# A change to a kernel

A Trainium2 kernel in raw Bass. Each change is traced through the code before it is run; then its result is given, and at the end why.

## The inputs

From the reference program:

~~~python
D_MODEL = 1024
BATCH = 1
SEQ = 256
DEPTH = 1
ATT_HEADS = 16
ATT_KV_HEADS = 2
ATT_HEAD_DIM = 64
WINDOW = 128
ROPE_DIM = ATT_HEAD_DIM // 4
ROPE_THETA = 500000.0
ML_HEADS = 8
ML_QK_DIM = 64
ML_V_DIM = 128
ML_CHUNK = 64
GATE_CAP = 15.0
PEER_HEADS = 8
PEER_KEY_DIM = 128
N_KEYS = 128
N_EXPERTS = N_KEYS * N_KEYS
PEER_TOPK = 16
PEER_TOKEN_BLOCK = 128
EPS = 1e-6
ATT_Q_W = ATT_HEADS * ATT_HEAD_DIM
ATT_KV_W = ATT_KV_HEADS * ATT_HEAD_DIM
ML_QK_W = ML_HEADS * ML_QK_DIM
ML_V_W = ML_HEADS * ML_V_DIM
IN_SPLITS = (ATT_Q_W, ATT_KV_W, ATT_KV_W, ML_QK_W, ML_QK_W, ML_V_W, ML_HEADS, ML_HEADS, ML_V_W, D_MODEL, D_MODEL)
IN_WIDTH = ATT_Q_W + 2 * ATT_KV_W + 2 * ML_QK_W + 2 * ML_V_W + 2 * ML_HEADS + 2 * D_MODEL
SB_HEADS = 8
SB_HEAD_DIM = 64
SB_WIDTH = SB_HEADS * SB_HEAD_DIM
Q_BLOCK = 128
HG_HEADS = 4
HG_KEY_DIM = 128
HG_VAL_DIM = 128
HG_KEY_WIDTH = HG_HEADS * HG_KEY_DIM
HG_WIDTH = HG_HEADS * HG_VAL_DIM
HG_CHUNK = 64
MIX_WIDTH = SB_WIDTH + HG_WIDTH
def setup_inputs(seed=0):
    out = dict(first_inputs(seed))
    for name, value in second_inputs(seed + 1).items():
        if name != "x":
            out[name + "_2"] = value
    return out
def setup_inputs(seed=0):
    import zlib
    import numpy as np
    out = dict(_drawn_inputs(seed))
    spreads = {}
    factors = {'ml_i_bias': 8.0,
     'q_norm_gain': 6.15,
     'k_norm_gain': 6.124,
     'attn_sinks': 28.399,
     'ml_out_norm_gain': 3.222,
     'norm1_g_2': 4.511,
     'q_norm_g_2': 25.824,
     'k_norm_g_2': 27.954,
     'lb_table_2': 3.214,
     'hg_norm_g_2': 8.0,
     'norm2_g_2': 13.508}
    for name, (base, spread) in spreads.items():
        noise = np.random.default_rng([zlib.crc32(name.encode()), seed]).standard_normal(out[name].shape)
        drawn = base * np.exp(spread * noise) if base else spread * noise
        out[name] = __import__('jax').numpy.asarray(drawn.astype(out[name].dtype))
    for name, factor in factors.items():
        out[name] = (out[name] * factor).astype(out[name].dtype)
    return out
~~~

## The kernel

This version passes the check below. Parts that the changes do not touch are left out, as marked.

~~~python
from contextlib import ExitStack
import numpy as np
import concourse.bass as bass
from concourse import mybir
F32 = mybir.dt.float32
R32 = mybir.dt.float32r
U32 = mybir.dt.uint32
I32 = mybir.dt.int32
ALU = mybir.AluOpType
ACT = mybir.ActivationFunctionType
AX = mybir.AxisListType.X
P = 128
S = 256
NB = S // P
D = 1024
KT = D // P
EPS = 1e-6
NEG = -1e30
AH, AKV, AD = 16, 2, 64
ROPE = AD // 4
RH = ROPE // 2
ROPE_THETA = 500000.0
MH, MQ, MV = 8, 64, 128
CAP = 15.0
# ... lines 25 to 28 left out
AK0 = AQ0 + AH * AD
AV0 = AK0 + AKV * AD
MQ0 = AV0 + AKV * AD
MK0 = MQ0 + MH * MQ
MV0 = MK0 + MH * MQ
MI0 = MV0 + MH * MV
MF0 = MI0 + MH
MO0 = MF0 + MH
# ... lines 37 to 39 left out
SH, SD = 8, 64
HH, HK, HV = 4, 128, 128
# ... lines 42 to 48 stand in the diff
W2N = 3 * SBW + 2 * HH * HK + 2 * HGW + 2 * D
CW = 512
LB = 3
# ... lines 52 to 54 left out
LOG_EXP = "natural_log_exp_and_others"
HALF = CW // 2
SLOTS = 2
# ... lines 58 to 67 left out
def build(nc, a, out):
    ctx = ExitStack()
    with ctx:
        def sb(name, shape, dt=F32):
            return ctx.enter_context(nc.sbuf_tensor(name, shape, dt))
        made = {}
        def sem(name):
# ... lines 75 to 81 stand in the diff
        w_hi = sb("w_hi", [P, 2, KT, HALF], R32)
        w_lo = sb("w_lo", [P, 2, KT, HALF], R32)
# ... lines 84 to 86 left out
        hT_lo = sb("hT_lo", [P, KT, S], R32)
        hT_hi = sb("hT_hi", [P, KT, S], R32)
# ... lines 89 to 91 left out
        ps = ctx.enter_context(nc.psum_tensor("ps", [P, 8, 512], F32))
        class Area:
            def __init__(self, at=0):
                self.at = at
            def take(self, *shape, dt=F32):
                n = int(np.prod(shape))
                v = (arena_r if dt == R32 else arena)[:, self.at:self.at + n]
                self.at += n
                assert self.at <= 23808, self.at
                if dt not in (F32, R32):
                    v = v.bitcast(dt)
                if len(shape) > 1:
                    names = "abcdef"[:len(shape)]
                    v = v.rearrange(f"p ({' '.join(names)}) -> p {' '.join(names)}",
                                    **{k: s for k, s in zip(names[1:], shape[1:])})
                return v
        ident = sb("ident", [P, P])
# ... lines 109 to 112 left out
            restart64 = shared.enter_context(nc.sbuf_tensor("restart64", [P, HH * S], F32))
# ... lines 114 to 120 stand in the diff
        freq = sb("freq", [P, RH])
# ... lines 122 to 126 left out
        p1 = one.take(NB, AH * AD + 2 * AKV * AD + 2 * MH)
        at_gates = one.at
        sga = one.take(KT, S)
        sgm = one.take(KT, S)
        mo = one.take(NB, MH * MV)
# ... lines 132 to 136 left out
        at_q = one.at
        qT = one.take(KT, S)
        kT = one.take(AKV, S)
        at_att = one.at
# ... lines 141 to 143 left out
        wl = one.take(MH, 3, P)
        at_kd = one.at
        kd = one.take(NB, 2 * AKV * AD)
# ... lines 147 to 154 stand in the diff
        hmT_hi = Area(at_mq).take(KT, S, dt=R32)
        hmT_lo = Area(at_mva).take(KT, S, dt=R32)
        mixT_hi = Area(at_att).take(KT, S, dt=R32)
        mixT_lo = Area(at_att + KT * S).take(KT, S, dt=R32)
        def probs_of(k):
            b, _, n = ATT_GROUPS[k]
# ... lines 161 to 163 left out
        two = Area()
# ... lines 165 to 232 left out
        eps_col = sb("eps_col", [P, 1])
        sbgain = sb("sbgain", [P, 2])
        hgain = sb("hgain", [P, 1])
        lbt = sb("lbt", [P, 2, HH])
        lbs = sb("lbs", [P, 5, HH])
        hst2 = sb("hst2", [P, 3, NB, 2 * SH])
# ... lines 239 to 245 stand in the diff
        aT = sb("aT", [P, NB, MH])
        em = sb("em", [P, NB, MH])
        rows = sb("rows", [MH, 6, S])
        den = sb("den", [P, 4, NB, MH])
# ... lines 250 to 260 left out
        w1 = wview(a["w_in"])
        chunks = []
        halves = []
        def add_split(name, *views):
            for g in range(len(views)):
                halves.append((len(chunks), g))
# ... lines 267 to 273 stand in the diff
        NW1 = len(chunks)
        for nm in ("w_branch_attn", "w_branch_mlstm", "w_out"):
            for c in range(2):
                add_columns(nm, wview(a[nm]), c * CW)
        NML = NW1 + 2
# ... lines 279 to 286 left out
        for nm, c in w2_order:
# ... lines 288 to 290 left out
        for nm, t in (("branch_sb", 0), ("branch_hg", KU)):
# ... lines 292 to 306 left out
        unit = {half: 2 * u for u, half in enumerate(halves)}
# ... lines 308 to 310 left out
        FLAT = ("down", "branch_sb", "branch_hg")
# ... lines 312 to 315 left out
        for n, (nm, views) in enumerate(chunks):
            for g in range(len(views)):
                per_slot[n % SLOTS, g] = per_slot.get((n % SLOTS, g), 0) + 16
                loads[n, g] = per_slot[n % SLOTS, g]
# ... lines 320 to 363 stand in the diff
        REST0 = 14
# ... lines 365 to 377 left out
        def _(sp):
            for b in range(NB):
                sp.dma_start(xres[:, b, :], a["x"][b * P:(b + 1) * P, :]).then_inc(sem(f"x_loaded{b}"), 16)
            for n, (nm, views) in enumerate(chunks):
# ... lines 382 to 392 left out
                for g, v in enumerate(views):
                    m = n - SLOTS
                    if m >= 0:
                        for half in ((g,) if len(chunks[m][1]) == 2 else (0,)):
                            sp.wait_ge(sem("lo_ready"), unit[m, half] + 2)
                    if nm == "down":
                        to = raw_half(n, g).rearrange("p (r t) c -> p r (t c)", r=2)
                    elif nm in FLAT:
                        to = raw_half(n, g).rearrange("p t c -> p (t c)").rearrange("p (t c) -> p t c", c=CW)
                    else:
                        to = raw_half(n, g)[:, :, 0:v.shape[2]]
                    if n in (0, NPEER) and g == 0:
# ... lines 405 to 410 stand in the diff
                    sp.wait_ge(sem("x5_ready"), 2 * b + e + 1)
                    sp.dma_start(out[b * P:(b + 1) * P, es], xres[:, b, es]).then_inc(sem("stored"), 16)
            sp.wait_ge(sem("stored"), NB * 2 * 16)
        @block.gpsimd
        def _(pool):
            step = [0]
            def link(ins):
                step[0] += 1
                ins.then_inc(sem("pool_step"), 1)
                pool.wait_ge(sem("pool_step"), step[0])
# ... lines 421 to 477 left out
            for g in range(NB * PH):
                if g % PR == 0:
                    pool.wait_ge(sem("routed"), g // PR + 1)
                for k in range(TOPK):
                    if g:
                        pool.wait_ge(sem("row_free"), (g - 1) * TOPK + k + 1)
                    elif k == ARENA_ROWS:
                        pool.wait_ge(sem("unit_used"), unit[NPEER - 1, 1] + 2)
# ... lines 486 to 489 left out
                lower_parts(pool, n, g)
# ... lines 491 to 500 stand in the diff
                for u, ts, cols in split_units(n, g):
# ... lines 502 to 521 stand in the diff
            for b in range(NB):
                for t in range(KT):
                    if t % (KT // 2) == 0:
                        pe.wait_ge(sem("xn_ready"), 2 * b + t // (KT // 2) + 1)
                    ins = pe.transpose(ps[:, t // 2, (t % 2) * S + b * P:(t % 2) * S + (b + 1) * P], xn1[:, b, t * P:(t + 1) * P], ident[:])
# ... lines 527 to 537 stand in the diff
                ins.then_inc(sem("qk_turned"), 1)
            def attend(k):
# ... lines 540 to 549 left out
                    ins.then_inc(sem("att_done"), 1)
# ... lines 551 to 560 left out
                    ins.then_inc(sem("probs_turned"), 1)
                if k < NATT:
# ... lines 563 to 565 left out
                        pe.wait_ge(sem("qkT_ready"), NB)
# ... lines 567 to 569 left out
                    for i in range(n):
                        h = h0 + i
                        r = slice((h % 2) * AD, (h % 2 + 1) * AD)
                        ins = pe.matmul(ps[:, 4 + i % 2, (i // 2) * nk:(i // 2 + 1) * nk], qT[r, h // 2, b * P:(b + 1) * P],
                                        kT[r, h // (AH // AKV), 0:nk], start=True, stop=True)
# ... lines 575 to 581 stand in the diff
                                        start=True, stop=True)
                ins.then_inc(sem("gates_turned"), 1)
            def spread(_):
# ... lines 585 to 624 left out
                        ins.then_inc(sem("in_turned"), 1)
            def turn_x2(i):
                pe.wait_ge(sem("x2_ready"), i + 1)
                for t in (2 * i, 2 * i + 1):
                    for b in range(NB):
# ... lines 630 to 642 stand in the diff
                for what, k in after1[i]:
# ... lines 644 to 676 left out
                        ins.then_inc(sem("in_turned"), 1)
# ... lines 678 to 797 left out
                ins.then_inc(sem("in_turned"), 1)
# ... lines 799 to 840 left out
                        pe.wait_ge(sem("in_low"), LOW_X4 + 2)
# ... lines 842 to 848 left out
        def _(act):
            step = [0]
            def link(ins):
                step[0] += 1
# ... lines 853 to 861 stand in the diff
                act.wait_ge(sem(f"x_loaded{b}"), 16)
                link(act.activation(xn1[:, b, :], xres[:, b, :], ACT.Square, accum_out=ss[:, b:b + 1]))
                link(act.activation(ms[:, b:b + 1], ss[:, b:b + 1], ACT.Ln, scale=1.0 / D, bias=eps_col[:, 0:1]))
                act.activation(rr[:, b:b + 1], ms[:, b:b + 1], ACT.Exp, scale=-0.5).then_inc(sem("r_ready"), 1)
            upper_parts(act, 0, 0)
            act.wait_ge(sem("gain_loaded"), 16)
# ... lines 868 to 892 stand in the diff
                    ins = act.activation(mva[:, :, 4 * c + 2 * g:4 * c + 2 * g + 2, 0:MV], bank.rearrange("p (b h v) -> p b h v", b=NB, v=MV), ACT.Copy)
# ... lines 894 to 903 stand in the diff
                ins.then_inc(sem("p1_evac"), 1)
# ... lines 905 to 920 stand in the diff
                if 2 <= k < NATT + 2:
                    act.wait_ge(sem("probs_turned"), k - 1)
# ... lines 923 to 925 left out
                if k >= 3:
                    b, h0, n = ATT_GROUPS[k - 3]
                    act.activation(attT_hi[:, h0 // 2:(h0 + n) // 2, b * P:(b + 1) * P],
                                   ps[:, 3, 0:n * AD].rearrange("p (a b) -> p a b", b=P), ACT.Copy).then_inc(sem("att_hi"), 1)
                if k < NATT:
# ... lines 931 to 933 left out
                    for i in range(n):
# ... lines 935 to 943 stand in the diff
            def gate_rows(_):
                act.wait_ge(sem("gates_turned"), 1)
                act.activation(rows[:, 0:2, :], ps[0:MH, 3, :].rearrange("p (a b) -> p a b", a=2), ACT.Copy).then_inc(sem("rows_gates"), 1)
            def row_exp(_):
                act.wait_ge(sem("m_rows"), 1)
                act.activation(rows[:, 5, :], rows[:, 5, :], ACT.Exp, scale=-1.0).then_inc(sem("rows_ready"), 1)
            def spread(part):
                if part == 0:
                    act.wait_ge(sem("m_spread"), 1)
                    act.activation(aT[:], ps[:, 3, 0:NB * MH].rearrange("p (a b) -> p a b", a=NB), ACT.Copy)
# ... lines 954 to 961 stand in the diff
                    act.wait_ge(sem("num_done"), h + 1)
                    bank = ps[:, 6 + h % 2, 0:2 * (MV + 1)].rearrange("p (a b) -> p a b", a=2)
                    act.activation(hraw[:, :, h, :], bank, ACT.Copy)
                    for b in range(NB):
# ... lines 966 to 1005 stand in the diff
            def upper_x2(i):
                act.wait_ge(sem("in_turned"), TURNED_X2 + i + 1)
                for t in (2 * i, 2 * i + 1):
                    act.activation(hT_hi[:, t, :], ps[:, 4 + i, (t % 2) * S:(t % 2 + 1) * S], ACT.Copy, scale=gcol[:, 1, t:t + 1]).then_inc(sem("in_hi"), 1)
            def squares_x2(i):
                act.wait_ge(sem("x2_ready"), i + 1)
                for b in range(NB):
                    act.activation(sqx[:, b, i, :], xres[:, b, i * HALF:(i + 1) * HALF], ACT.Square, accum_out=ssq[:, b, i:i + 1]).then_inc(sem("x_sq"), 1)
# ... lines 1014 to 1079 left out
                act.wait_ge(sem("in_turned"), TURNED_X3 + 4 * b + t // 2 + 1)
                bs = slice(b * P, (b + 1) * P)
                act.activation(hT_hi[:, t, bs], ps[:, t // 2, (t % 2) * S + b * P:(t % 2) * S + (b + 1) * P], ACT.Copy,
                               scale=gcol[:, 2, t:t + 1]).then_inc(sem("in_hi"), 1)
# ... lines 1084 to 1221 left out
                act.wait_ge(sem("in_turned"), TURNED_X4 + i + 1)
                for t in (2 * i, 2 * i + 1):
                    act.activation(hT_hi[:, t, :], ps[:, 4 + i, (t % 2) * S:(t % 2 + 1) * S], ACT.Copy, scale=gcol[:, 3, t:t + 1]).then_inc(sem("in_hi"), 1)
# ... lines 1225 to 1270 left out
        def _(dve):
            step = [0]
            def link(ins):
                step[0] += 1
                ins.then_inc(sem("dve_step"), 1)
                dve.wait_ge(sem("dve_step"), step[0])
            for b in range(NB):
                dve.wait_ge(sem("r_ready"), b + 1)
                for c in range(2):
                    dve.tensor_scalar(xn1[:, b, c * CW:(c + 1) * CW], xres[:, b, c * CW:(c + 1) * CW], rr[:, b:b + 1], None,
                                      ALU.mult).then_inc(sem("xn_ready"), 1)
            for t in range(KT):
# ... lines 1283 to 1289 stand in the diff
            flat = [ang[:, k, :, :].rearrange("p a b -> p (a b)") for k in range(4)]
# ... lines 1291 to 1295 left out
            link(dve.tensor_scalar(flat[2], flat[1], np.pi, -2 * np.pi, ALU.is_gt, ALU.mult))
# ... lines 1297 to 1352 stand in the diff
                m3 = mask_band[:, 1 - b:2, :].rearrange("p a b -> p (a b)").unsqueeze(1)
                x, a_ = probs_of(k), am[:, k % 3, :, :]
                dve.wait_ge(sem("scores"), k + 1)
                if k >= 3:
                    dve.wait_ge(sem("probs_turned"), k - 2)
# ... lines 1358 to 1389 left out
                dve.wait_ge(sem("wl_ready"), h + 1)
# ... lines 1391 to 1402 left out
            dve.tensor_tensor(den[:, 3, :, :], den[:, 2, :, :], ssn[:], ALU.mult).then_inc(sem("hm_var"), 1)
            dve.wait_ge(sem("hm_root"), 1)
# ... lines 1405 to 1410 left out
                ins.then_inc(sem("hm_tok"), 1)
# ... lines 1412 to 1426 stand in the diff
                t = slice(2 * k, 2 * k + 2)
                dve.tensor_tensor(mixT_lo[:, t, :], ps[:, 4 + k, :].rearrange("p (a b) -> p a b", a=2),
                                  mixT_hi[:, t, :].bitcast(F32), ALU.subtract).then_inc(sem("mixed"), 1)
            for k, (n, g) in enumerate(halves_of(NML, NO1)):
                t = slice(2 * k, 2 * k + 2)
                bank = ps[:, 4 + k, :].rearrange("p (a b) -> p a b", a=2)
                dve.wait_ge(sem("unit_used"), unit[n, g] + 2)
# ... lines 1434 to 1444 left out
                    dve.wait_ge(sem("in_hi"), HI_X2 + 2 * i + 2)
                    dve.scalar_tensor_tensor(out=hT_lo[:, t, :], in0=ps[:, 4 + i, (t % 2) * S:(t % 2 + 1) * S], scalar=gcol[:, 1, t:t + 1],
                                             in1=hT_hi[:, t, :].bitcast(F32), op0=ALU.mult, op1=ALU.subtract).then_inc(sem("in_low"), 1)
# ... lines 1448 to 1552 left out
                dve.wait_ge(sem("in_hi"), HI_X3 + KT * b + t // 2 * 2 + 2)
# ... lines 1554 to 1566 left out
                lower_x3(1, t).then_inc(sem("in_low"), 1)
# ... lines 1568 to 1630 left out
            def take(k):
                dve.wait_ge(sem("level_done"), k + 1)
                if k == NLEV:
                    ins = dve.tensor_copy(ATx, ps[:, 6, :].rearrange("p (h t) -> p h t", h=HH))
                else:
                    m = ident[:] if k == 0 else lev_mask[:, k - 1, :]
                    for b in range(NB):
                        ins = dve.copy_predicated(AT[:, b, :, :], m.bitcast(U32).unsqueeze(1).broadcast_to([P, HH, P]),
                                                  ps[:, 6 + b, :].rearrange("p (h t) -> p h t", h=HH))
                ins.then_inc(sem("level_taken"), 1)
                dve.wait_ge(sem("level_taken"), k + 1)
# ... lines 1642 to 1713 left out
                    dve.wait_ge(sem("in_hi"), HI_X4 + 2 * i + 2)
                    dve.scalar_tensor_tensor(out=hT_lo[:, t, :], in0=ps[:, 4 + i, (t % 2) * S:(t % 2 + 1) * S], scalar=gcol[:, 3, t:t + 1],
                                             in1=hT_hi[:, t, :].bitcast(F32), op0=ALU.mult, op1=ALU.subtract).then_inc(sem("in_low"), 1)
# ... lines 1717 to 1746 left out
def lay_out(inp):
    c = np.ascontiguousarray
    f = lambda k: np.asarray(inp[k])
    col = lambda v: v.reshape(KT, P).T
    rep = lambda v: np.broadcast_to(v, (P,) + v.shape)
    return {
# ... lines 1753 to 1755 left out
        "w_branch_mlstm": c(f("w_branch_mlstm")[0]),
# ... lines 1757 to 1763 stand in the diff
        "freq": c(rep(inv_freq())),
# ... lines 1765 to 1774 left out
        "sbgain": c(np.stack([np.tile(f(k)[0], 2) for k in ("q_norm_g_2", "k_norm_g_2")], 1)),
# ... lines 1776 to 1788 left out
~~~

## The check

Each version is built for the chip and then run in the instruction-level simulator with its race detector on. The run must end, and the outputs must be finite and agree with the reference within bounds. A version can fail by a data race, a semaphore race, a deadlock, NaN or inf, wrong values, a read of memory that it has not written, or a refusal by the build. The simulator fills memory that was never written with NaN and refuses most reads of bytes that still belong to an earlier tile. The race detector takes semaphore waits and drains, with what follows from them, as order. Queue order serves between TensorE's matmuls and transposes, except in the row-tile case below; on another engine it does not order a compute instruction's write after an earlier compute instruction's read, whatever the distance. It also counts as data races, when nothing orders them, two engines on one PSUM bank and 32-partition quadrant, reads included; two matmuls from different row tiles of one tiling mode into one bank and quadrant; and two Pool instructions in which different Q7 cores both read or both write the same 16 partitions, the cores being counted from each operand's start partition. A wait on an engine's compute instruction covers its earlier compute instructions. Most reads of SBUF or PSUM bytes last written under another tensor's name are refused, padding included.

## Change 1, to the kernel above

~~~diff
--- before.py
+++ after.py
@@ -42,7 +42,7 @@
 LEVELS = (1, 2, 4, 8, 16, 32, 64, 128)
 ATT_GROUPS = ((0, 0, 8), (0, 8, 8), (1, 0, 4), (1, 4, 4), (1, 8, 4), (1, 12, 4))
 NATT = len(ATT_GROUPS)
-ABANK = (3, 2, 0, 1)
+ABANK = (3, 1, 2, 0)
 SBW = SH * SD
 HGW = HH * HV
 FF = -(-8 * D // (3 * 256)) * 256
@@ -75,7 +75,7 @@
             if name not in made:
                 made[name] = ctx.enter_context(nc.semaphore(name))
             return made[name]
-        NSMALL = 9
+        NSMALL = 8
         with ExitStack() as shared:
             rows_w = shared.enter_context(nc.sbuf_tensor("rows_w", [P, 8, 2 * D], F32))
         ring = sb("ring", [P, SLOTS, KT, CW])
@@ -114,7 +114,9 @@
         sel = sb("sel", [P, MH, P])
         gcol = sb("gcol", [P, 4, KT])
         mlgain = sb("mlgain", [P, KT])
-        qkgain = sb("qkgain", [P, 2, AD])
+        qkgain = sb("qkgain", [P, 2, ROPE])
+        qkcol = sb("qkcol", [P, 2])
+        turn = sb("turn", [P, 4, 2, NB, RH])
         sinks = sb("sinks", [P, AH])
         ifbias = sb("ifbias", [P, 2, MH])
         pos_i = sb("pos_i", [P, NB], I32)
@@ -147,8 +149,10 @@
         at_junk = at_kd + PH * NKEY
         hjunk = Area(at_junk).take(P)
         xn1 = Area(at_wl).take(NB, D)
-        sq = Area(at_gates).take((AH + AKV) * AD)
-        rt = Area(at_gates + 2048).take(4, AH + AKV, RH)
+        first_hi = Area(at_q).take(KT, HALF + 2 * MH, dt=R32)
+        first_lo = Area(at_att).take(KT, HALF + 2 * MH, dt=R32)
+        sq = Area(at_gates).take(NB * HALF)
+        rt = Area(at_gates + 512).take(4, NB, 4, RH)
         pt = Area(at_gates + 3072).take(8, P)
         hraw = Area(at_q).take(NB, MH, MV + 1)
         hs = Area(at_wl).take(NB, MH, MV)
@@ -239,7 +243,7 @@
         ang = sb("ang", [P, 4, NB, RH])
         cs = sb("cs", [P, 2, NB, RH])
         posf = sb("posf", [P, NB])
-        hst = sb("hst", [P, 3, AH + AKV])
+        hst = sb("hst", [P, 3, 8])
         am = sb("am", [P, 3, 6, 8])
         ssn = sb("ssn", [P, NB, MH])
         gt = sb("gt", [P, 4, NB, MH])
@@ -267,7 +271,7 @@
             chunks.append((name, views))
         def add_columns(name, w, c0):
             add_split(name, *[w[:, :, c0 + g * HALF:c0 + (g + 1) * HALF] for g in range(2)])
-        add_split("kv", w1[:, :, AK0:MQ0], w1[:, :, MI0:MO0])
+        add_split("kv", w1[:, :, AK0:MQ0])
         for nm, c0, c1 in (("aq", AQ0, AK0), ("mq", MQ0, MK0), ("mk", MK0, MV0), ("mv", MV0, MI0), ("mo", MO0, GA0), ("gates", GA0, W1N)):
             for c in range(c0, c1, CW):
                 add_columns(nm, w1, c)
@@ -320,44 +324,54 @@
         def slot_sem(n, g):
             return sem(f"w_loaded{n % SLOTS}{'ab'[g]}")
         def raw_half(n, g):
-            half = ring[:, n % SLOTS, :, :].rearrange("p t c -> p (t c)")[:, g * KT * HALF:(g + 1) * KT * HALF]
+            half = ring[:, n % SLOTS, :, :].rearrange("p t c -> p (t c)")
+            if n == 0:
+                return half[:, 0:KT * (HALF + 2 * MH)].rearrange("p (t c) -> p t c", c=HALF + 2 * MH)
+            half = half[:, g * KT * HALF:(g + 1) * KT * HALF]
             return half.rearrange("p (t c) -> p t c", c=HALF)
         def split_units(n, g):
-            cols = HALF if chunks[n][0] in FLAT else chunks[n][1][g].shape[2]
+            cols = HALF if chunks[n][0] in FLAT else chunks[n][1][g].shape[2] + (2 * MH if n == 0 else 0)
             return [(unit[n, g] + v, slice(v * KU, (v + 1) * KU), cols) for v in range(2)]
+        def hi_of(n, u):
+            return w_hi[:, u // 2 % 2] if n else first_hi
+        def lo_of(n, u):
+            return w_lo[:, u // 2 % 2] if n else first_lo
         def upper_parts(act, n, g, first=0):
             for u, t, cols in split_units(n, g)[first:]:
                 if n in (0, NPEER) and g == 0 and t.start == 0:
                     act.wait_ge(sem(f"unit_loaded{n}"), 16)
                 else:
                     act.wait_ge(slot_sem(n, g), loads[n, g])
+                if n == 0 and t.start == 0:
+                    act.wait_ge(sem("gate_cols"), 16)
                 if u >= 4:
                     act.wait_ge(sem("unit_used"), u - 3)
-                act.activation(w_hi[:, u // 2 % 2, t, 0:cols], raw_half(n, g)[:, t, 0:cols], ACT.Copy).then_inc(sem("hi_ready"), 1)
+                act.activation(hi_of(n, u)[:, t, 0:cols], raw_half(n, g)[:, t, 0:cols], ACT.Copy).then_inc(sem("hi_ready"), 1)
                 if n == NPEER and g == 0 and first == 0:
                     break
         def lower_parts(pool, n, g):
             for u, t, cols in split_units(n, g):
                 pool.wait_ge(sem("hi_ready"), u + 1)
-                pool.tensor_tensor(w_lo[:, u // 2 % 2, t, 0:cols], raw_half(n, g)[:, t, 0:cols], w_hi[:, u // 2 % 2, t, 0:cols].bitcast(F32),
+                pool.tensor_tensor(lo_of(n, u)[:, t, 0:cols], raw_half(n, g)[:, t, 0:cols], hi_of(n, u)[:, t, 0:cols].bitcast(F32),
                                    ALU.subtract).then_inc(sem("lo_ready"), 1)
         def halves_of(first, last):
-            return [(n, g) for n in range(first, last) for g in range(2)]
+            return [(n, g) for n in range(first, last) for g in range(len(chunks[n][1]))]
         halves1 = halves_of(0, NPEER)
-        N1H = 2 * NW1
-        TURN = 9
-        ATT0 = 11
+        N1H = len(halves_of(0, NW1))
+        NQK = len(halves_of(0, 3))
+        TURN = 6
+        ATT0 = 8
         MEM0 = ATT0 + NATT + 3
         after1 = [[] for _ in halves1]
-        after1[3].append(("gate_rows", 0))
-        after1[5].append(("spread", 0))
+        after1[2].append(("gate_rows", 0))
+        after1[4].append(("spread", 0))
         after1[TURN].append(("turn_qk", 0))
-        after1[ATT0].append(("turn_qk", 1))
+        after1[TURN + 1].append(("turn_qk", 1))
         for k in range(NATT + 3):
             after1[ATT0 + k].append(("attend", k))
         for j in range(MH // 2 + 1):
             after1[MEM0 + j].append(("memory", j))
-        after1[N1H + 1].append(("turn_hm", 0))
+        after1[N1H - 1].append(("turn_hm", 0))
         BATCHES = SH // 2
         NLEV = len(LEVELS)
         LEV0 = 9
@@ -405,6 +419,10 @@
                         sp.dma_start(to[:, 0:KU, :], v[:, 0:KU, :]).then_inc(sem(f"unit_loaded{n}"), 16)
                         to, v = to[:, KU:KT, :], v[:, KU:KT, :]
                     sp.dma_start(to, v).then_inc(slot_sem(n, g), 16)
+                if n == 1:
+                    for t, v in (("ifbias", ifbias[:]), ("qkgain", qkgain[:]), ("qkcol", qkcol[:]), ("sinks", sinks[:]),
+                                 ("mlgain", mlgain[:]), ("sbgain", sbgain[:]), ("hgain", hgain[:]), ("lbt", lbt[:])):
+                        sp.dma_start(v, a[t]).then_inc(sem("small_loaded"), 16)
             for b in range(NB):
                 for e in range(2):
                     es = slice(e * CW, (e + 1) * CW)
@@ -491,10 +509,12 @@
         @block.tensor
         def _(pe):
             n_half = [0]
-            def begin_half(evac, first):
+            def begin_half(evac, first, apart=0):
                 h = n_half[0]
-                if h - first >= LB:
-                    pe.wait_ge(sem(evac), h - first - LB + 1)
+                if h - first >= LB + apart:
+                    pe.wait_ge(sem(evac), h - first - LB + 1 - apart)
+                elif h - first >= LB:
+                    pe.wait_ge(sem("qk_left"), h - first - LB + 1)
                 n_half[0] += 1
                 return ps[:, (h - first) % LB, :]
             def split_half(n, g, tok, bank, x_hi=hT_hi, x_lo=hT_lo, mixed=None, fresh=None):
@@ -502,20 +522,20 @@
                     pe.wait_ge(sem("lo_ready"), u + 1)
                     if mixed is not None:
                         pe.wait_ge(sem("mixed"), mixed + ts.stop // 2)
-                    hi, lo = w_hi[:, u // 2 % 2], w_lo[:, u // 2 % 2]
+                    hi, lo = hi_of(n, u), lo_of(n, u)
                     for t in range(ts.start, ts.stop):
                         if fresh is not None:
                             pe.wait_ge(sem("in_low"), fresh + max(t + 1, 2))
                         for j in range(2):
                             js = slice(j * P, (j + 1) * P)
                             if tok:
-                                to = bank[:, j * cols:(j + 1) * cols]
+                                to = bank[:, j * cols:(j + 1) * cols] if n else ps[:, 3 * j, 0:cols]
                                 parts = ((x_hi[:, t, js], hi[:, t, 0:cols]), (x_hi[:, t, js], lo[:, t, 0:cols]), (x_lo[:, t, js], hi[:, t, 0:cols]))
                             else:
                                 to = bank[:, j * S:(j + 1) * S]
                                 parts = ((hi[:, t, js], x_hi[:, t, :]), (hi[:, t, js], x_lo[:, t, :]), (lo[:, t, js], x_hi[:, t, :]))
                             for e, (still, moving) in enumerate(parts):
-                                ins = pe.matmul(to, still, moving, start=(t == 0 and j == 0 and e == 0), stop=(t == KT - 1 and e == 2),
+                                ins = pe.matmul(to, still, moving, start=(t == 0 and (j == 0 or n == 0) and e == 0), stop=(t == KT - 1 and e == 2),
                                                 skip_group_check=True)
                     ins.then_inc(sem("unit_used"), 1)
             pe.wait_ge(sem("ident_ready"), 1)
@@ -527,11 +547,11 @@
                     if b and t % 2:
                         ins.then_inc(sem("in_turned"), 1)
             def turn_qk(b):
-                pe.wait_ge(sem("qk_rotated"), b + 1)
+                pe.wait_ge(sem("qk_rotated"), 1)
                 if b:
                     pe.wait_ge(sem("qkT_ready"), b)
                 else:
-                    pe.wait_ge(sem("wl_ready"), MH)
+                    pe.wait_ge(sem("wl_masked"), 1)
                 for j in range(10):
                     src = p1[:, b, j * P:(j + 1) * P] if j < 8 else kd[:, b, (j - 8) * P:(j - 7) * P]
                     ins = pe.transpose(ps[:, 4 + j // 4, (j % 4) * P:(j % 4 + 1) * P], src, ident[:])
@@ -575,7 +595,7 @@
                     ins.then_inc(sem("scores"), 1)
             def gate_rows(_):
                 pe.wait_ge(sem("gates_tok"), 1)
-                pe.wait_ge(sem("in_low"), KT)
+                pe.wait_ge(sem("qk_left"), 1)
                 for k in range(2):
                     for b in range(NB):
                         ins = pe.matmul(ps[0:MH, 3, k * S + b * P:k * S + (b + 1) * P], gt[:, k, b, :], ident[:],
@@ -630,13 +650,13 @@
                         ins = pe.transpose(ps[:, 4 + i, (t % 2) * S + b * P:(t % 2) * S + (b + 1) * P], xres[:, b, t * P:(t + 1) * P], ident[:])
                 ins.then_inc(sem("in_turned"), 1)
             do = {"turn_qk": turn_qk, "attend": attend, "gate_rows": gate_rows, "spread": spread, "memory": memory, "turn_hm": turn_hm}
-            for i, (n, g) in enumerate(halves1[0:2 * NML]):
+            for i, (n, g) in enumerate(halves1[0:N1H + 4]):
                 if i < N1H:
-                    split_half(n, g, chunks[n][0] in ("aq", "kv", "mv", "mo"), begin_half("p1_evac", 0), fresh=None if i else 0)
+                    split_half(n, g, chunks[n][0] in ("aq", "kv", "mv", "mo"), begin_half("p1_evac", 0, NQK), fresh=None if i else 0)
                 else:
                     k = i - N1H
                     if k:
-                        pe.wait_ge(sem("p1_evac"), N1H + k - 3)
+                        pe.wait_ge(sem("p1_evac"), N1H + k - 3 - NQK)
                     else:
                         pe.wait_ge(sem("att_split"), NATT)
                     split_half(n, g, False, ps[:, ABANK[k], :], attT_hi, attT_lo)
@@ -853,9 +873,9 @@
                 ins.then_inc(sem("act_step"), 1)
                 act.wait_ge(sem("act_step"), step[0])
             act.dma_start(gcol[:], a["gcol"]).then_inc(sem("gain_loaded"), 16)
-            for n, (t, v) in enumerate((("mlgain", mlgain[:]), ("qkgain", qkgain[:]), ("sinks", sinks[:]),
-                         ("ifbias", ifbias[:]), ("pos", pos_i[:]), ("freq", freq[:]), ("sbgain", sbgain[:]), ("hgain", hgain[:]), ("lbt", lbt[:]))):
-                act.dma_start(v, a[t]).then_inc(sem("small_loaded"), 16)
+            act.dma_start(raw_half(0, 0)[:, :, HALF:HALF + 2 * MH], w1[:, :, MI0:MO0]).then_inc(sem("gate_cols"), 16)
+            for t, v in (("pos", pos_i[:]), ("freq", freq[:])):
+                act.dma_start(v, a[t]).then_inc(sem("pos_loaded"), 16)
             act.preload_act_table_set(LOG_EXP)
             act.wait_ge(sem("ident_ready"), 1)
             for b in range(NB):
@@ -868,25 +888,28 @@
             for t in range(KT):
                 act.wait_ge(sem("in_turned"), t // 2 + 1)
                 act.activation(hT_hi[:, t, :], ps[:, t // 2, (t % 2) * S:(t % 2 + 1) * S], ACT.Copy, scale=gcol[:, 0, t:t + 1]).then_inc(sem("in_hi"), 1)
-            upper_parts(act, 0, 1)
+            upper_parts(act, *halves1[1])
             act.wait_ge(sem("masks_ready"), 1)
             act.wait_ge(sem("small_loaded"), NSMALL * 16)
             seen = [chunks[n][0] for n in range(N2)]
             def leave1(n, g):
-                h = 2 * n + g
+                h = unit[n, g] // 2
                 nm = chunks[n][0]
                 c = seen[:n].count(nm)
                 act.wait_ge(sem("unit_used"), unit[n, g] + 2)
                 bank = ps[:, h % LB, :]
                 col = c * CW + g * HALF
                 by_block = bank.rearrange("p (b c) -> p b c", b=NB)
+                if nm == "kv":
+                    act.activation(p1[:, :, AV0:MQ0], ps[:, 0:4:3, AKV * AD:HALF], ACT.Copy)
+                    act.activation(p1[:, :, MQ0:MQ0 + 2 * MH], ps[:, 0:4:3, HALF:HALF + 2 * MH], ACT.Copy).then_inc(sem("gates_left"), 1)
+                    act.activation(sq[:, 0:NB * AKV * AD].rearrange("p (b c) -> p b c", b=NB), ps[:, 0:4:3, 0:AKV * AD],
+                                   ACT.Square).then_inc(sem("qk_squared"), 1)
+                    return
                 if nm == "aq":
-                    ins = act.activation(p1[:, :, col:col + HALF], by_block, ACT.Copy)
-                elif nm == "kv" and g == 0:
-                    ins = act.activation(p1[:, :, AK0:MQ0], by_block, ACT.Copy)
-                elif nm == "kv":
-                    ins = act.activation(p1[:, :, MQ0:MQ0 + 2 * MH], bank[:, 0:NB * 2 * MH].rearrange("p (b c) -> p b c", b=NB), ACT.Copy)
-                elif nm in ("mq", "mk"):
+                    act.activation(sq, bank, ACT.Square).then_inc(sem("qk_squared"), 1)
+                    return
+                if nm in ("mq", "mk"):
                     dst = mqT if nm == "mq" else mkT
                     ins = act.activation(dst[:, 2 * g:2 * g + 2, :], bank.rearrange("p (a b) -> p a b", a=2), ACT.Copy)
                 elif nm == "mv":
@@ -894,10 +917,6 @@
                 elif nm == "mo":
                     ins = act.activation(mo[:, :, col:col + HALF], by_block, ACT.Copy)
                 else:
-                    if h < N1H - 2:
-                        act.wait_ge(sem("probs_turned"), min(NATT, 4 + (h - (N1H - 8)) // 2))
-                    else:
-                        act.wait_ge(sem("att_done"), NATT)
                     dst = sga if c < 2 else sgm
                     t = 4 * (c % 2) + 2 * g
                     ins = act.activation(dst[:, t:t + 2, :], bank.rearrange("p (a b) -> p a b", a=2), ACT.Sigmoid)
@@ -905,16 +924,20 @@
             def sines(_):
                 act.wait_ge(sem("angles"), 1)
                 act.activation(cs[:], ang[:, 2:4, :, :], ACT.Sin).then_inc(sem("sines"), 1)
+                act.wait_ge(sem("gates_raw"), 1)
+                act.activation(gt[:, 2:4, :, :], gt[:, 0:2, :, :], ACT.Tanh, scale=1.0 / CAP).then_inc(sem("gates_tanh"), 1)
                 act.preload_act_table_set(LOG_EXP)
-            def qk_root(b):
-                act.wait_ge(sem("qk_ms"), b + 1)
-                link(act.activation(hst[:, 1, :], hst[:, 0, :], ACT.Ln))
+            def qk_root(i):
+                act.wait_ge(sem("qk_ms"), i + 1)
+                link(act.activation(hst[:, 1, :], hst[:, 0, :], ACT.Ln, scale=1.0 / AD, bias=eps_col[:, 0:1]))
                 act.activation(hst[:, 2, :], hst[:, 1, :], ACT.Exp, scale=-0.5).then_inc(sem("qk_root"), 1)
             def turn_qk(b):
                 act.wait_ge(sem("qk_turned"), b + 1)
                 for j in range(2):
-                    act.activation(qT[:, 4 * j:4 * j + 4, b * P:(b + 1) * P], ps[:, 4 + j, :].rearrange("p (a b) -> p a b", a=4), ACT.Copy)
-                act.activation(kT[:, :, b * P:(b + 1) * P], ps[:, 6, 0:S].rearrange("p (a b) -> p a b", a=2), ACT.Copy).then_inc(sem("qkT_ready"), 1)
+                    act.activation(qT[:, 4 * j:4 * j + 4, b * P:(b + 1) * P], ps[:, 4 + j, :].rearrange("p (a b) -> p a b", a=4), ACT.Copy,
+                                   scale=qkcol[:, 0:1])
+                act.activation(kT[:, :, b * P:(b + 1) * P], ps[:, 6, 0:S].rearrange("p (a b) -> p a b", a=2), ACT.Copy,
+                               scale=qkcol[:, 1:2]).then_inc(sem("qkT_ready"), 1)
             def attend(k):
                 if k >= 3:
                     act.wait_ge(sem("att_done"), k - 2)
@@ -935,9 +958,6 @@
                         act.activation(x[:, i, :], x[:, i, :], ACT.Exp, bias=a_[:, 1, i:i + 1], accum_out=a_[:, 2, i:i + 1])
                     act.activation(a_[:, 4, 0:n], a_[:, 3, 0:n], ACT.Exp).then_inc(sem("exps"), 1)
             def gates_soft(_):
-                act.wait_ge(sem("gates_raw"), 1)
-                act.activation(gt[:, 2:4, :, :], gt[:, 0:2, :, :], ACT.Tanh, scale=1.0 / CAP).then_inc(sem("gates_tanh"), 1)
-                act.preload_act_table_set(LOG_EXP)
                 act.wait_ge(sem("gates_cap"), 1)
                 link(act.activation(gt[:, 2, :, :], gt[:, 1, :, :], ACT.Exp, scale=-1.0))
                 act.activation(gt[:, 3, :, :], gt[:, 2, :, :], ACT.Ln, bias=1.0).then_inc(sem("gates_soft"), 1)
@@ -954,8 +974,7 @@
                     link(act.activation(em[:], ps[:, 3, NB * MH:2 * NB * MH].rearrange("p (a b) -> p a b", a=NB), ACT.Copy))
                     act.wait_ge(sem("wl_masked"), 1)
                 for h in ((0, 1, 2), (3, 4, 5), (6, 7))[part]:
-                    act.activation(wl[:, h, 0, :], wl[:, h, 0, :], ACT.Exp, bias=aT[:, 0, h:h + 1])
-                    act.activation(wl[:, h, 1, :], ps[:, 4 + h // 2, (h % 2) * S + P:(h % 2 + 1) * S], ACT.Exp, bias=aT[:, 0, h:h + 1])
+                    act.activation(wl[:, h, 0:2, :], wl[:, h, 0:2, :], ACT.Exp, bias=aT[:, 0, h:h + 1])
                     act.activation(wl[:, h, 2, :], wl[:, h, 2, :], ACT.Exp, bias=aT[:, 1, h:h + 1]).then_inc(sem("wl_ready"), 1)
             def memory(j):
                 for h in (2 * j - 2, 2 * j - 1):
@@ -966,40 +985,42 @@
                         ins = act.activation(hjunk, bank[:, b, 0:MV], ACT.Square, accum_out=ssn[:, b, h:h + 1])
                         link(ins)
                     act.sem_inc(sem("num_evac"), 1)
+            def hm_root(_):
+                act.preload_act_table_set(LOG_EXP)
+                act.wait_ge(sem("hm_var"), 1)
+                link(act.activation(den[:, 2, :, :], den[:, 3, :, :], ACT.Ln, scale=1.0 / MV, bias=eps_col[:, 0:1]))
+                act.activation(den[:, 2, :, :], den[:, 2, :, :], ACT.Exp, scale=-0.5).then_inc(sem("hm_root"), 1)
             def mo_gate(_):
-                act.wait_ge(sem("p1_evac"), N1H - 8)
+                act.wait_ge(sem("p1_evac"), N1H - 8 - NQK)
                 act.activation(mo, mo, ACT.Sigmoid).then_inc(sem("mo_ready"), 1)
             act1 = [[] for _ in halves1]
+            act1[0].append((sines, 0))
             act1[1].append((gates_soft, 0))
-            act1[2].append((sines, 0))
-            act1[3].append((gate_rows, 0))
-            act1[4].append((row_exp, 0))
+            for i in range(NQK):
+                act1[i].append((qk_root, i))
+            act1[2].append((gate_rows, 0))
+            act1[3].append((row_exp, 0))
             for part in range(3):
-                act1[6 + part].append((spread, part))
-            act1[8].append((qk_root, 0))
-            act1[10].append((qk_root, 1))
+                act1[5 + part].append((spread, part))
             act1[TURN].append((turn_qk, 0))
-            act1[ATT0].append((turn_qk, 1))
+            act1[TURN + 1].append((turn_qk, 1))
             for k in range(NATT + 3):
                 act1[ATT0 + k].append((attend, k))
             act1[MEM0 - 1].append((mo_gate, 0))
             for j in range(1, MH // 2 + 1):
                 act1[MEM0 + j].append((memory, j))
+            act1[MEM0 + MH // 2 + 1].append((hm_root, 0))
             for i, (n, g) in enumerate(halves1[0:N1H]):
                 leave1(n, g)
                 upper_parts(act, *halves1[i + 2])
                 for part, k in act1[i]:
                     part(k)
-            act.preload_act_table_set(LOG_EXP)
-            act.wait_ge(sem("hm_var"), 1)
-            link(act.activation(den[:, 2, :, :], den[:, 3, :, :], ACT.Ln, scale=1.0 / MV, bias=eps_col[:, 0:1]))
-            act.activation(den[:, 2, :, :], den[:, 2, :, :], ACT.Exp, scale=-0.5).then_inc(sem("hm_root"), 1)
-            for n, g in halves_of(NW1 + 1, NML):
-                upper_parts(act, n, g)
             for t in range(KT):
                 act.wait_ge(sem("in_turned"), TURNED_HM + t // 2 + 1)
                 act.activation(hmT_hi[:, t, :], ps[:, 4 + t // 2, (t % 2) * S:(t % 2 + 1) * S], ACT.Copy,
                                scale=mlgain[:, t:t + 1]).then_inc(sem("in_hi"), 1)
+            for n, g in halves_of(NW1 + 1, NML):
+                upper_parts(act, n, g)
             def upper_mix1(k):
                 act.wait_ge(sem("mixed_sum"), k + 1)
                 act.activation(mixT_hi[:, 2 * k:2 * k + 2, :], ps[:, 4 + k, :].rearrange("p (a b) -> p a b", a=2), ACT.Copy).then_inc(sem("mixed_hi"), 1)
@@ -1283,7 +1304,7 @@
                 dve.wait_ge(sem("in_hi"), t // 2 * 2 + 2)
                 dve.scalar_tensor_tensor(out=hT_lo[:, t, :], in0=ps[:, t // 2, (t % 2) * S:(t % 2 + 1) * S], scalar=gcol[:, 0, t:t + 1],
                                          in1=hT_hi[:, t, :].bitcast(F32), op0=ALU.mult, op1=ALU.subtract).then_inc(sem("in_low"), 1)
-            dve.wait_ge(sem("small_loaded"), NSMALL * 16)
+            dve.wait_ge(sem("pos_loaded"), 2 * 16)
             link(dve.tensor_copy(posf[:], pos_i[:]))
             for b in range(NB):
                 link(dve.tensor_scalar(ang[:, 0, b, :], freq[:], posf[:, b:b + 1], None, ALU.mult))
@@ -1297,56 +1318,73 @@
             link(dve.tensor_tensor(flat[1], flat[1], flat[2], ALU.add))
             link(dve.tensor_scalar(flat[2], flat[1], PI_IN, -PI_IN, ALU.min, ALU.max))
             dve.tensor_scalar(flat[3], flat[0], PI_IN, -PI_IN, ALU.min, ALU.max).then_inc(sem("angles"), 1)
-            dve.wait_ge(sem("p1_evac"), 2)
-            mif = p1[:, :, AV0 + AKV * AD:AV0 + AKV * AD + 2 * MH]
+            dve.wait_ge(sem("small_loaded"), NSMALL * 16)
+            dve.wait_ge(sem("gates_left"), 1)
+            mif = p1[:, :, MQ0:MQ0 + 2 * MH]
             for k in range(2):
                 ins = dve.tensor_tensor(gt[:, k, :, :], mif[:, :, k * MH:(k + 1) * MH], ifbias[:, k:k + 1, :].broadcast_to([P, NB, MH]), ALU.add)
             ins.then_inc(sem("gates_raw"), 1)
+            for first in (0, AD):
+                dve.memset(qkcol[first:first + ROPE, :], 1.0)
+            dve.wait_ge(sem("sines"), 1)
+            for k, (wave, side) in enumerate(((0, 0), (1, 1), (0, 1), (1, 0))):
+                ins = dve.tensor_tensor(turn[:, k, :, :, :], cs[:, wave, :, :].unsqueeze(1).broadcast_to([P, 2, NB, RH]),
+                                        qkgain[:, :, side * RH:(side + 1) * RH].unsqueeze(2).broadcast_to([P, 2, NB, RH]), ALU.mult)
+            link(ins)
+            def qk_squares(i):
+                n = NB * (4 if i else AKV)
+                dve.wait_ge(sem("qk_squared"), i + 1)
+                dve.tensor_reduce(hst[:, 0, 0:n], sq[:, 0:n * AD].rearrange("p (h d) -> p h d", d=AD), AX, ALU.add).then_inc(sem("qk_ms"), 1)
+            def qk_rotate(i):
+                n = 4 if i else AKV
+                bank = ps[:, i % LB, :].rearrange("p (b c) -> p b c", b=NB) if i else ps[:, 0:4:3, 0:AKV * AD]
+                first = (i - 1) * HALF if i else AK0
+                to = p1[:, :, first:first + n * AD].rearrange("p b (h d) -> p b h d", d=AD)
+                dve.wait_ge(sem("qk_root"), i + 1)
+                root = hst[:, 2, 0:NB * n].rearrange("p (b h) -> p b h", b=NB)
+                dve.tensor_tensor(to, bank.rearrange("p b (h d) -> p b h d", d=AD), root.unsqueeze(3).broadcast_to([P, NB, n, AD]),
+                                  ALU.mult).then_inc(sem("qk_left"), 1)
+                dve.wait_ge(sem("qk_left"), i + 1)
+                x1, x2 = to[:, :, :, 0:RH], to[:, :, :, RH:ROPE]
+                for k, x in enumerate((x1, x2, x2, x1)):
+                    ins = dve.tensor_tensor(rt[:, k, :, 0:n, :], x, turn[:, k, 0 if i else 1, :, :].unsqueeze(2).broadcast_to([P, NB, n, RH]), ALU.mult)
+                link(ins)
+                dve.tensor_tensor(x1, rt[:, 0, :, 0:n, :], rt[:, 1, :, 0:n, :], ALU.subtract)
+                ins = dve.tensor_tensor(x2, rt[:, 2, :, 0:n, :], rt[:, 3, :, 0:n, :], ALU.add)
+                if i == 0:
+                    link(ins)
+                    kdv = kd.rearrange("p b (h two d) -> p b h two d", two=2, d=AD)
+                    for two in range(2):
+                        ins = dve.tensor_copy(kdv[:, :, :, two, :], to)
+                return ins
+            qk_squares(0)
             dve.wait_ge(sem("gates_tanh"), 1)
             dve.tensor_scalar(gt[:, 0:2, :, :], gt[:, 2:4, :, :], CAP, None, ALU.mult).then_inc(sem("gates_cap"), 1)
+            qk_rotate(0)
+            qk_squares(1)
             dve.wait_ge(sem("gates_soft"), 1)
             dve.tensor_scalar(gt[:, 1, :, :], gt[:, 3, :, :], -1.0, None, ALU.mult).then_inc(sem("gates_tok"), 1)
+            qk_rotate(1)
+            qk_squares(2)
+            qk_rotate(2)
             dve.wait_ge(sem("rows_gates"), 1)
             link(dve.tensor_tensor_scan(rows[:, 2, :], ones[0:MH, 0:1].broadcast_to([MH, S]), rows[:, 1, :], 0.0, ALU.mult, ALU.add))
             link(dve.tensor_tensor(rows[:, 3, :], rows[:, 0, :], rows[:, 2, :], ALU.subtract))
             link(dve.tensor_tensor_scan(rows[:, 4, :], rows[:, 3, :], rows[:, 3, :], 0.0, ALU.max, ALU.max))
             link(dve.tensor_tensor(rows[:, 5, :], rows[:, 2, :], rows[:, 4, :], ALU.add))
             dve.tensor_scalar(rows[:, 4, :], rows[:, 4, :], -1.0, None, ALU.mult).then_inc(sem("m_rows"), 1)
+            qk_squares(3)
+            qk_rotate(3)
+            qk_squares(4)
+            qk_rotate(4).then_inc(sem("qk_rotated"), 1)
             dve.wait_ge(sem("m_spread"), 1)
             mi3 = mask_inc[:].unsqueeze(1)
             for j in range(4):
                 bank = ps[:, 4 + j, :].rearrange("p (h b c) -> p h b c", h=2, b=2)
+                dve.tensor_copy(wl[:, 2 * j:2 * j + 2, 1, :], bank[:, :, 1, :])
                 dve.tensor_tensor(wl[:, 2 * j:2 * j + 2, 0, :], bank[:, :, 0, :], mi3.broadcast_to([P, 2, P]), ALU.add)
                 ins = dve.tensor_tensor(wl[:, 2 * j:2 * j + 2, 2, :], bank[:, :, 1, :], mi3.broadcast_to([P, 2, P]), ALU.add)
             ins.then_inc(sem("wl_masked"), 1)
-            dve.wait_ge(sem("p1_evac"), 6)
-            NH = AH + AKV
-            for b in range(NB):
-                qk = p1[:, b, 0:NH * AD]
-                qk3 = qk.rearrange("p (h d) -> p h d", d=AD)
-                sq3 = sq.rearrange("p (h d) -> p h d", d=AD)
-                link(dve.tensor_tensor(sq, qk, qk, ALU.mult))
-                link(dve.tensor_reduce(hst[:, 0, :], sq3, AX, ALU.add))
-                dve.tensor_scalar(hst[:, 0, :], hst[:, 0, :], 1.0 / AD, EPS, ALU.mult, ALU.add).then_inc(sem("qk_ms"), 1)
-                dve.wait_ge(sem("qk_root"), b + 1)
-                link(dve.tensor_tensor(qk3, qk3, hst[:, 2, :].unsqueeze(2).broadcast_to([P, NH, AD]), ALU.mult))
-                dve.tensor_tensor(qk3[:, 0:AH, :], qk3[:, 0:AH, :], qkgain[:, 0:1, :].broadcast_to([P, AH, AD]), ALU.mult)
-                link(dve.tensor_tensor(qk3[:, AH:NH, :], qk3[:, AH:NH, :], qkgain[:, 1:2, :].broadcast_to([P, AKV, AD]), ALU.mult))
-                if b == 0:
-                    dve.wait_ge(sem("sines"), 1)
-                x1, x2 = qk3[:, :, 0:RH], qk3[:, :, RH:ROPE]
-                co = cs[:, 0, b:b + 1, :].broadcast_to([P, NH, RH])
-                si = cs[:, 1, b:b + 1, :].broadcast_to([P, NH, RH])
-                dve.tensor_tensor(rt[:, 0, :, :], x1, co, ALU.mult)
-                dve.tensor_tensor(rt[:, 1, :, :], x2, si, ALU.mult)
-                dve.tensor_tensor(rt[:, 2, :, :], x2, co, ALU.mult)
-                link(dve.tensor_tensor(rt[:, 3, :, :], x1, si, ALU.mult))
-                dve.tensor_tensor(x1, rt[:, 0, :, :], rt[:, 1, :, :], ALU.subtract)
-                link(dve.tensor_tensor(x2, rt[:, 2, :, :], rt[:, 3, :, :], ALU.add))
-                kk = p1[:, b, AK0:AV0].rearrange("p (h d) -> p h d", d=AD)
-                kdv = kd[:, b, :].rearrange("p (h two d) -> p h two d", two=2, d=AD)
-                dve.tensor_copy(kdv[:, :, 0, :], kk)
-                dve.tensor_copy(kdv[:, :, 1, :], kk).then_inc(sem("qk_rotated"), 1)
             def scores_in(k):
                 b, h0, n = ATT_GROUPS[k]
                 nk = P * (b + 1)
@@ -1412,15 +1450,14 @@
             def gate_att(k):
                 bank = ps[:, ABANK[k], :].rearrange("p (a b) -> p a b", a=2)
                 n, g = halves1[N1H + k]
-                dve.wait_ge(sem("p1_evac"), N1H)
+                dve.wait_ge(sem("p1_evac"), N1H - NQK)
                 dve.wait_ge(sem("unit_used"), unit[n, g] + 2)
                 link(dve.tensor_tensor(bank, bank, sga[:, 2 * k:2 * k + 2, :], ALU.mult))
-            gate_att(0)
             for t in range(KT):
                 dve.wait_ge(sem("in_hi"), HI_HM + t // 2 * 2 + 2)
                 dve.scalar_tensor_tensor(out=hmT_lo[:, t, :], in0=ps[:, 4 + t // 2, (t % 2) * S:(t % 2 + 1) * S], scalar=mlgain[:, t:t + 1],
                                          in1=hmT_hi[:, t, :].bitcast(F32), op0=ALU.mult, op1=ALU.subtract).then_inc(sem("in_low"), 1)
-            for k in range(1, 4):
+            for k in range(4):
                 gate_att(k)
             def mix_low(k):
                 dve.wait_ge(sem("mixed_hi"), k + 1)
@@ -1757,7 +1794,8 @@
         "w_out": c(f("w_out")[0]),
         "gcol": c(np.stack([col(f(k)[0]) for k in ("norm1_gain", "norm2_gain", "norm1_g_2", "norm2_g_2")], 1)),
         "mlgain": c(col(f("ml_out_norm_gain")[0])),
-        "qkgain": c(rep(np.stack([f("q_norm_gain")[0], f("k_norm_gain")[0]]))),
+        "qkgain": c(rep(np.stack([f("q_norm_gain")[0], f("k_norm_gain")[0]])[:, 0:ROPE])),
+        "qkcol": c(np.stack([np.tile(f(k)[0], 2) for k in ("q_norm_gain", "k_norm_gain")], 1)),
         "sinks": c(rep(f("attn_sinks")[0])),
         "ifbias": c(rep(np.stack([f("ml_i_bias")[0], f("ml_f_bias")[0]]))),
         "pos": c(f("positions").reshape(NB, P).T.astype(np.int32)),
~~~

### Trace

1. Hunks in order.
- ABANK becomes (3, 1, 2, 0): PSUM banks of the attention branch.
- NSMALL 9 to 8; eight small loads go to SP under `n == 1`, and `pos`, `freq` go to ACT under `pos_loaded`.
- `qkgain` shrinks to ROPE columns; `qkcol` [P,2] and `turn` [P,4,2,NB,RH] are new.
- Arena: `first_hi`, `first_lo` (KT x 272), `sq` 512 words, `rt` 256 words.
- `hst` becomes [P,3,8].
- Chunk 0 ("kv") has one half, plus 16 gate columns by a separate DMA (`gate_cols`).
- `raw_half`, `split_units`, `hi_of`, `lo_of`, `halves_of` treat n = 0 apart; TURN, ATT0 and N1H are renumbered.
- PE: `begin_half` gets `apart`; for n = 0 the two token blocks go to `ps[:, 3 * j, 0:cols]`, banks 0 and 3; `turn_qk` and `gate_rows` waits change.
- ACT: kv and aq are squared out of PSUM; new semaphores are `gates_left` and `qk_squared`; Sin and Tanh are merged; qT and kT get scales; `spread` and `hm_root` move.
- DVE: `qk_squares` reads `sq` and raises `qk_ms`, `qk_rotate` reads PSUM directly and raises `qk_left`; `wl` block 1 is copied; `gate_att(0)` moves.
- Host layout: `qkgain` is cut, `qkcol` added.

2. Small loads. SP issues 8 DMAs, so `small_loaded` reaches 128 = `NSMALL * 16`, the value both waiters use. `pos_loaded` reaches 32 = `2 * 16`. The full count means that all the data has landed. `qkcol` is then overwritten by `dve.memset(qkcol[first:first + ROPE, :], 1.0)` at partitions 0 and 64, after the `small_loaded` wait. ACT reads it after `qk_turned`, which follows `qk_rotated`, a later DVE instruction. Ordered.

3. Ring of chunk 0. KT*(HALF+16) = 8*272 = 2176 words, spilling 128 words into the second half of slot 0. Does chunk 2 overwrite the spill early? For n = 2, m = 0, `len(chunks[m][1])` is 1, so both halves wait `unit[0, 0] + 2` = 2 on `lo_ready`. Pool's second lower part is after ACT's upper part of the same unit. Closed. `gate_cols` is awaited by ACT before unit 0, and Pool follows through `hi_ready`.

4. Bank turnover on PE. NQK = 1 + 2 + 2 = 5. h = 3: 3 < 3 + 5, so `qk_left` >= 1. h = 7: `qk_left` >= 5. h = 8: `p1_evac` >= 8 - 3 + 1 - 5 = 1, the evacuation of h = 5, the former user of bank 2. The last `qk_left` wait is met by `qk_rotate(4)`. ACT's squares precede through `qk_squared`, `qk_ms`, `qk_root`, `qk_left`. Closed for h >= 3.

5. Does the first half itself start on free banks? At h = 0 `begin_half` waits for nothing. Before it PE turns xn1: `pe.transpose(ps[:, t // 2, ...], xn1[...])` for t = 0..7, filling banks 0 to 3; t = 6, 7 lie in bank 3. ACT reads them by `act.activation(hT_hi[:, t, :], ps[:, t // 2, ...])`, and DVE by `hT_lo ... in0=ps[:, t // 2, ...]`.
In `split_half(0, 0, ...)` at t = 0 the waits are `lo_ready` >= 1 and `pe.wait_ge(sem("in_low"), fresh + max(t + 1, 2))` = 2. That value says DVE has finished t = 0, 1, so bank 0 is free. The j = 0 write to bank 0 is safe. The j = 1 write goes to `ps[:, 3 * j, 0:cols]` = bank 3, columns 0:272, with start=True.

6. Could another wait order that write? `lo_ready` 1 comes from Pool after `hi_ready` 1, and ACT's `upper_parts(act, 0, 0)` stands before its hT_hi loop, so it proves nothing about bank 3. The first `in_low` increments prove `in_hi` >= 2 only. Bank 3 would need `in_low` 8, which PE reaches only at t = 7, after having written bank 3 in seven rounds. ACT's reads of t = 6, 7 wait on `in_turned` 4, raised before the matmuls, and on nothing that the matmuls raise. So PE's writes to bank 3 and the ACT and DVE reads of bank 3 are unordered. The bytes overlap too: columns 0:256 are t = 6, and 256:272 the start of t = 7. The Trainium skill's PSUM page says the hardware neither arbitrates nor stalls TensorE writing a bank and quadrant that ScalarE or VectorE accesses; it raises a collision error. It also destroys data: the start matmul overwrites the transposed tile before hT_hi[:, 6] has been formed. The old first half held both blocks in bank 0, for which 2 was enough.

7. Remaining DVE code. `qk_squares(0)` has n = NB * AKV = 4 and writes `hst[:, 0, 0:4]`. ACT's `qk_root(0)` runs Ln over `hst[:, 0, :]`, 8 columns. Who writes columns 4:8? `qk_squares(1)` does, but after `qk_rotate(0)` has waited for `qk_root` 1. No printed line initialises them. `hst` is a fresh tensor, so columns 4:8 hold the NaN fill there. `qk_rotate(0)` takes only columns 0:4, so the NaN stays out of the rotated keys, but the read itself is a second fault, met after the kv half has finished.

8. `sq` reuse: ACT's Square of half i + 1 comes after `qk_root(i)`, which waited `qk_ms` i + 1, so DVE has read `sq`. `rt` is 4*2*4*8 = 256 words at +512, clear of `sq` (512) and of `pt` at +3072. The rotation is x1·cos·g0 - x2·sin·g1 and x2·cos·g1 + x1·sin·g0, as it should be. The rotation writes x1 only after `link(ins)` of the reads. Closed.

9. Progress at the front: ACT `leave1(0)` raises `gates_left`; DVE `gates_raw`; ACT `sines` has already raised `sines` and then takes `gates_raw`; DVE goes on to `qk_squares(0)`, `gates_tanh`, `gates_cap`; ACT `qk_root(0)`, then `gates_soft` after half 1. `gate_rows` waits `qk_left` 1, which frees bank 3 of kv. No cycle.

10. `first_hi` takes 2176 of the 2560 words of qT and kT; qT is written after `qk_turned`, long after PE's units 0 and 1. The span from at_att to the next live buffer is partly left out, so `first_lo` is not judged.

11. Weighing. Two faults stand: the unordered kv write to bank 3, certain on every schedule and met at the first matmuls, and the unwritten columns of `hst` read at `qk_root(0)`, later. The forecast is a failure by a data race on PSUM bank 3 between TensorE and the ScalarE and VectorE reads of the turned xn1; a NaN or unwritten-read report from `hst` is the next likely.

Verdict before the run: it fails with a data race (chance of passing: 4 in 100).

### Result

The version failed with a data race.

~~~text
PsumBankConflict: PSUM bank conflict (core 0): PE WRITE(ps) and the earlier Activation READ(ps) both use PSUM bank 3, partitions 0-31, and nothing orders them: the earlier instruction is Activation instruction #20 and engine PE is only synchronized with Activation instructions through #14.
Prior Instruction I-8234 : ACT Activation wait:S[in_turned]>=4 out=[dt.float32r@hT_hi_set+1792:[[2048, 128], [1, 256]]] in=[dt.float32@ps_set+1792:[[4096, 128], [1, 256]], 0, dt.float32@gcol_set+7:[[32, 128], [1, 1]], 0] func=ActivationFunctionType.Copy  update:S[in_hi]++1
Current Instruction I-1810 :  PE Matmult out=[dt.float32@ps_set+1536:[[4096, 128], [1, 272]]] in=[dt.float32r@arena_r_set+12848:[[23808, 128], [1, 272]], dt.float32r@hT_hi_set+128:[[2048, 128], [1, 128]]] start_tensor_calc=True stop_tensor_calc=False tile_size=(128, 128) tile_position=(0, 0) 
~~~

## Trying a fix

Steps 5 and 6 found this: Activation #20, reading ps offset 1792 for `gcol` column 7, is the last bank 3 tile, while PE, known only through #14, writes offset 1536. PE needs `in_low` KT before its first matmul. Step 7's unwritten `hst` columns need narrower Ln and Exp.

~~~diff
--- before.py
+++ after.py
@@ -526,5 +526,5 @@
                     for t in range(ts.start, ts.stop):
                         if fresh is not None:
-                            pe.wait_ge(sem("in_low"), fresh + max(t + 1, 2))
+                            pe.wait_ge(sem("in_low"), fresh + (max(t + 1, 2) if n else KT))
                         for j in range(2):
                             js = slice(j * P, (j + 1) * P)
@@ -930,6 +930,7 @@
             def qk_root(i):
                 act.wait_ge(sem("qk_ms"), i + 1)
-                link(act.activation(hst[:, 1, :], hst[:, 0, :], ACT.Ln, scale=1.0 / AD, bias=eps_col[:, 0:1]))
-                act.activation(hst[:, 2, :], hst[:, 1, :], ACT.Exp, scale=-0.5).then_inc(sem("qk_root"), 1)
+                n = NB * (4 if i else AKV)
+                link(act.activation(hst[:, 1, 0:n], hst[:, 0, 0:n], ACT.Ln, scale=1.0 / AD, bias=eps_col[:, 0:1]))
+                act.activation(hst[:, 2, 0:n], hst[:, 1, 0:n], ACT.Exp, scale=-0.5).then_inc(sem("qk_root"), 1)
             def turn_qk(b):
                 act.wait_ge(sem("qk_turned"), b + 1)
~~~

`in_low` 8 follows the last DVE read of bank 3, and DVE's `in_hi` waits cover ACT's reads. All eight transposes and tiles are independent of PE's matmuls, so the stronger wait adds no cycle. `qk_root(0)` now reads only the four columns that `qk_squares(0)` writes, and `qk_rotate` takes no more. The remaining risk is a later fault hidden by this one, most likely in left-out lines on arena space or renumbered waits. Chance of passing: 80 in 100.

The patched version passed the check.

The pass confirms that `in_low` 8 orders the bank 3 reads before the kv writes; no chip run was made. The patch cures the race but orders more than it must: every kv matmul now waits for all of `hT_hi` and `hT_lo`. The matmuls into bank 0 need only `max(t + 1, 2)`, so "before its first matmul" is stricter than the fault asks; the value 8 is needed before the first write to bank 3. A free bank for the second block would likely keep it. The `hst` hunk was not run alone. "All eight transposes": the loops issue sixteen, for eight tiles. "PE, known only through #14" is loosely put: #14 is the last Activation instruction that PE is ordered after.

## Why change 1 failed

The deciding rule is from the Trainium skill's PSUM page: TensorE writing a bank and quadrant while another engine reads it collides, and such accesses are to be semaphore-guarded by bank and quadrant. Before the change both token blocks lay in bank 0, which the value 2 frees. A chip would be open to the error and to wrong hT values (not run).

The trace in hindsight. Steps 5 and 6 decided it, and the run bears them out.

Step 6 overstates one thing: "the start matmul overwrites the transposed tile before hT_hi[:, 6] has been formed". The accesses are only unordered, so the overwrite can happen but need not.

Step 7's second fault, `qk_root(0)` reading 8 columns of `hst` when 4 are written, was not reached in the failing run. The patched version lacks it, since it reads `hst[:, 0, 0:n]`. No run shows it failing, and an initialising write in left-out lines was not excluded. Step 10 left `first_lo` open because of left-out lines; the patched version passes with it unchanged.

To carry over. When a matmul output is moved to another PSUM bank, look up which earlier accesses to that bank by other engines the waits before its first write cover. A threshold that freed the old bank may not reach the new one's last user.
